# A change to a kernel

A Trainium2 kernel in Tile. Each change is traced through the code before it is run; then its result is given, and at the end why.

## The inputs

From the reference program:

~~~python
D_MODEL = 2048
BATCH = 1
SEQ = 256
DEPTH = 1
MEM_LEN = 256
MLA_HEADS = 8
Q_LORA = 512
KV_LORA = 512
QK_NOPE = 128
QK_ROPE = 64
V_HEAD = 128
ROPE_THETA = 10000.0
MLA_OUT = MLA_HEADS * V_HEAD
CONV_WIDTH = 1024
CONV_K = 3
X_HEADS = 4
X_HEAD_DIM = 256
X_WIDTH = X_HEADS * X_HEAD_DIM
D_FF = 5632
FFN_CONV_K = 3
N_BRANCH = 3
Q_BLOCK = 128
EPS = 1e-6
SPLITS = (Q_LORA, KV_LORA, QK_ROPE, CONV_WIDTH, CONV_WIDTH, CONV_WIDTH, X_WIDTH, N_BRANCH * D_MODEL)
IN_COLS = Q_LORA + KV_LORA + QK_ROPE + 3 * CONV_WIDTH + X_WIDTH + N_BRANCH * D_MODEL
kernel_name = "hybrid_mla_shortconv_memxattn_convffn_encoder"
_drawn_inputs = setup_inputs
def setup_inputs(seed: int = 0) -> dict:
    key = jax.random.key(seed)
    ks = jax.random.split(key, 24)
    L = DEPTH
    f32 = jnp.float32
    def nrm(k, shape, scale):
        return jax.random.normal(k, shape, f32) * scale
    def gain(k, shape):
        return 1.0 + 0.01 * jax.random.normal(k, shape, f32)
    return {
        "x": nrm(ks[0], (BATCH, SEQ, D_MODEL), 1.0),
        "mem": nrm(ks[1], (BATCH, MEM_LEN, D_MODEL), 1.0),
        "positions": jnp.broadcast_to(jnp.arange(SEQ, dtype=jnp.int32), (BATCH, SEQ)),
        "mix_norm": gain(ks[2], (L, D_MODEL)),
        "w_in": nrm(ks[3], (L, D_MODEL, IN_COLS), D_MODEL ** -0.5),
        "q_norm": gain(ks[4], (L, Q_LORA)),
        "w_uq": nrm(ks[5], (L, Q_LORA, MLA_HEADS * (QK_NOPE + QK_ROPE)), Q_LORA ** -0.5),
        "kv_norm": gain(ks[6], (L, KV_LORA)),
        "w_ukv": nrm(ks[7], (L, KV_LORA, MLA_HEADS * (QK_NOPE + V_HEAD)), KV_LORA ** -0.5),
        "w_o_mla": nrm(ks[8], (L, MLA_OUT, D_MODEL), MLA_OUT ** -0.5),
        "conv_w": nrm(ks[9], (L, CONV_K, CONV_WIDTH), CONV_K ** -0.5),
        "w_out_conv": nrm(ks[10], (L, CONV_WIDTH, D_MODEL), CONV_WIDTH ** -0.5),
        "mem_norm": gain(ks[11], (L, D_MODEL)),
        "w_mem_kv": nrm(ks[12], (L, D_MODEL, 2 * X_WIDTH), D_MODEL ** -0.5),
        "w_o_mem": nrm(ks[13], (L, X_WIDTH, D_MODEL), X_WIDTH ** -0.5),
        "gate_bias": nrm(ks[14], (L, N_BRANCH * D_MODEL), 0.01),
        "w_o": nrm(ks[15], (L, D_MODEL, D_MODEL), D_MODEL ** -0.5),
        "ffn_norm": gain(ks[16], (L, D_MODEL)),
        "w_up": nrm(ks[17], (L, D_MODEL, 2 * D_FF), D_MODEL ** -0.5),
        "ffn_conv_w": nrm(ks[18], (L, FFN_CONV_K, 2 * D_FF), FFN_CONV_K ** -0.5),
        "w_down": nrm(ks[19], (L, D_FF, D_MODEL), D_FF ** -0.5),
        "final_norm": gain(ks[20], (D_MODEL,)),
    }
def setup_inputs(seed=0):
    import zlib
    import numpy as np
    out = dict(_drawn_inputs(seed))
    spreads = {}
    factors = {'mix_norm': 5.858,
     'q_norm': 64.0,
     'kv_norm': 64.0,
     'mem_norm': 64.0,
     'gate_bias': 33.803,
     'ffn_norm': 64.0,
     'final_norm': 32.94}
    for name, (base, spread) in spreads.items():
        noise = np.random.default_rng([zlib.crc32(name.encode()), seed]).standard_normal(out[name].shape)
        drawn = base * np.exp(spread * noise) if base else spread * noise
        out[name] = __import__('jax').numpy.asarray(drawn.astype(out[name].dtype))
    for name, factor in factors.items():
        out[name] = (out[name] * factor).astype(out[name].dtype)
    return out
~~~

## The kernel

This version passes the check below.

~~~python
import math
from contextlib import ExitStack
import numpy as np
import concourse.bass as bass
import concourse.tile as tile
from concourse import mybir
from concourse._compat import with_exitstack
from concourse.masks import make_identity
F32 = mybir.dt.float32
F32R = mybir.dt.float32r
I32 = mybir.dt.int32
AF = mybir.ActivationFunctionType
ALU = mybir.AluOpType
AX = mybir.AxisListType
PSUM = bass.MemoryType.PSUM
P = 128
D = 2048
T = 256
KC = D // P
QL = 512
HEADS = 8
NOPE = 128
ROPE = 64
VD = 128
CW = 1024
XH = 4
XD = 256
FF = 5632
NFF = FF // P
NG = 2
GF = NFF // NG
EPS = 1e-6
WB = 2048
COLS = {}
_n = 0
for _name, _w in (
    ("mix", KC), ("mem", KC), ("qn", 4), ("kvn", 4), ("ffn", KC), ("fin", KC),
    ("gb", 3 * KC), ("cw", 3 * 8), ("invf", 1), ("sign", 1),
):
    COLS[_name] = _n
    _n += _w
NCOLS = _n
def _parts(c, bits, n):
    out = []
    for _ in range(n - 1):
        m, e = math.frexp(c)
        part = math.ldexp(round(math.ldexp(m, bits)), e - bits)
        out.append(part)
        c -= part
    out.append(c)
    return [float(np.float32(x)) for x in out]
TWO_PI = 2.0 * math.pi
STEP = 4096.0
COARSE = _parts(TWO_PI * STEP, 7, 5)
FINE = _parts(TWO_PI, 11, 4)
MAGIC = 12582912.0
PI_IN = 3.1415925
@with_exitstack
def tile_kernel(ctx: ExitStack, tc: tile.TileContext, a, out):
    nc = tc.nc
    ctx.enter_context(nc.allow_low_precision(reason="float32r halves hold float32 exactly"))
    const = ctx.enter_context(tc.tile_pool(name="const", bufs=1))
    raws = ctx.enter_context(tc.tile_pool(name="raws", bufs=3))
    his = ctx.enter_context(tc.tile_pool(name="his", bufs=3))
    los = ctx.enter_context(tc.tile_pool(name="los", bufs=2))
    slots = ctx.enter_context(tc.tile_pool(name="slots", bufs=55))
    tmp = ctx.enter_context(tc.tile_pool(name="tmp", bufs=2))
    tiny = ctx.enter_context(tc.tile_pool(name="tiny", bufs=2))
    mmps = ctx.enter_context(tc.tile_pool(name="mmps", bufs=5, space=PSUM))
    atps = ctx.enter_context(tc.tile_pool(name="atps", bufs=3, space=PSUM))
    def f32(ap):
        return ap.bitcast(F32)
    def slot(name, dtype=F32):
        return slots.tile([P, 2 * T], dtype, tag="slot", name=name)
    def half(t, i):
        return t[:, i * T : (i + 1) * T]
    def temp(name):
        tag, bufs = {"hl": ("hl", 2), "t": ("t", 3), "s": ("s", 2), "sq": ("sq", 3)}.get(name, ("w", 8))
        return tmp.tile([P, T], F32, tag=tag, name=name, bufs=bufs)
    cols = const.tile([P, NCOLS], F32, name="cols")
    nc.scalar.dma_start(cols, a["cols"])
    taps = const.tile([P, 6 * NFF], F32, name="taps")
    def col(name, i=0):
        if name == "fcw":
            return taps[:, i : i + 1]
        c = COLS[name] + i
        return cols[:, c : c + 1]
    ident = const.tile([P, P], F32, name="ident")
    make_identity(nc, ident)
    ones = const.tile([P, P], F32, name="ones")
    nc.gpsimd.memset(ones, 1.0)
    mhalf = const.tile([P, 2], F32, name="mhalf")
    nc.gpsimd.memset(mhalf, -0.5)
    def load(src, n=WB, pieces=1):
        raw = raws.tile([P, WB], F32, tag="raw", name="raw")
        w = n // pieces
        for i in range(pieces):
            s = slice(i * w, (i + 1) * w)
            nc.sync.dma_start(raw[:, s], src[:, s])
            yield raw
    def halves(raw, n=WB, pieces=1):
        hi = his.tile([P, WB], F32R, tag="hi", name="hi")
        lo = los.tile([P, WB], F32R, tag="lo", name="lo")
        w = n // pieces
        for i in range(pieces):
            s = slice(i * w, (i + 1) * w)
            nc.scalar.activation(hi[:, s], raw[:, s], AF.Copy)
            nc.vector.tensor_tensor(lo[:, s], raw[:, s], f32(hi[:, s]), op=ALU.subtract)
        return hi, lo
    def block(src, n=WB):
        return halves(next(load(src, n)), n)
    def psum(pool=mmps, tag="mm"):
        return pool.tile([P, 2 * T], F32, tag=tag, name="ps")
    def mm(hi, lo, off, xs):
        ps = psum()
        acc(ps, hi, lo, off, xs, True, True)
        return ps
    def acc(ps, hi, lo, off, xs, first, final):
        n = len(xs)
        for k, x in enumerate(xs):
            s = slice(off + k * P, off + (k + 1) * P)
            start, stop = first and k == 0, final and k == n - 1
            if stop:
                nc.tensor.matmul(ps[:, 0:T], lo[:, s], x[:, 0:T], start=False, stop=False)
                nc.tensor.matmul(ps, hi[:, s], x, start=start, stop=True)
            else:
                nc.tensor.matmul(ps, hi[:, s], x, start=start, stop=False)
                nc.tensor.matmul(ps[:, 0:T], lo[:, s], x[:, 0:T], start=False, stop=False)
    def acc1(ps, hi, lo, off, xs, first, final):
        p1 = ps[:, 0:T]
        n = len(xs)
        for k, x in enumerate(xs):
            s = slice(off + k * P, off + (k + 1) * P)
            start, stop = first and k == 0, final and k == n - 1
            nc.tensor.matmul(p1, hi[:, s], x[:, 0:T], start=start, stop=False)
            nc.tensor.matmul(p1, lo[:, s], x[:, 0:T], start=False, stop=False)
            nc.tensor.matmul(p1, hi[:, s], x[:, T:], start=False, stop=stop)
    def mm1(hi, lo, off, xs):
        ps = psum()
        acc1(ps, hi, lo, off, xs, True, True)
        return ps[:, 0:T]
    def total(ps):
        hl = temp("hl")
        nc.scalar.activation(hl, ps[:, T:], AF.Copy)
        t = temp("t")
        nc.vector.tensor_tensor(t, ps[:, 0:T], hl, op=ALU.add)
        return t
    def split(dst, src, gain=None):
        w = dst.shape[1] // 2
        if gain is None:
            nc.scalar.activation(dst[:, 0:w], src, AF.Copy)
            nc.vector.tensor_tensor(dst[:, w:], src, f32(dst[:, 0:w]), op=ALU.subtract)
        else:
            nc.scalar.activation(dst[:, 0:w], src, AF.Copy, scale=gain)
            nc.vector.scalar_tensor_tensor(
                dst[:, w:], src, gain, f32(dst[:, 0:w]), op0=ALU.mult, op1=ALU.subtract
            )
    def scaled(p1, by, name, gain=None):
        t = temp("t")
        nc.vector.tensor_tensor(t, p1, by, op=ALU.mult)
        d = slot(name, F32R)
        split(d, t, gain)
        return d
    def square_sum(sq, t, first):
        if first:
            nc.scalar.activation(sq, t, AF.Square)
        else:
            s = temp("s")
            nc.scalar.activation(s, t, AF.Square)
            nc.vector.tensor_tensor(sq, sq, s, op=ALU.add)
    def feature_sums(sq):
        ps = atps.tile([P, 2 * T], F32, tag="at", name="psm")
        for h in range(2):
            nc.tensor.matmul(
                ps[:, h : h + 1], sq[:, h * P : (h + 1) * P], ones[:, 0:1], start=True, stop=True
            )
        return ps[:, 0:2]
    def rsqrt(e, name):
        r = const.tile([P, 2], F32, name=name + "r")
        nc.gpsimd.tensor_tensor(r, e, mhalf, op=ALU.pow)
        return r
    def norm_factor(sq, n, name):
        e = tiny.tile([P, 2], F32, tag=name + "e", name=name + "e")
        nc.vector.tensor_scalar(e, feature_sums(sq), 1.0 / n, EPS, op0=ALU.mult, op1=ALU.add)
        return rsqrt(e, name)
    def spread(r, dst=None):
        ps = atps.tile([P, 2 * T], F32, tag="at", name="pss")
        for h in range(2):
            dg = tmp.tile([P, P], F32, tag="dg", name="dg")
            nc.vector.tensor_scalar(dg, ident, r[:, h : h + 1], None, op0=ALU.mult)
            nc.tensor.matmul(ps[:, h * P : (h + 1) * P], ones, dg, start=True, stop=True)
        if dst is None:
            return ps[:, 0:T]
        nc.scalar.activation(dst, ps[:, 0:T], AF.Copy)
        return dst
    class Tokens:
        def __init__(self, src, gain, name):
            self.src, self.gain, self.name = src, gain, name
            self.raw, self.xs = [], []
        def load(self, n):
            i = len(self.raw)
            t = self.raw[-1][0] if i % 2 else slots.tile([P, 2 * T], F32, tag="raw", name="xr", bufs=4)
            o = (i % 2) * T
            nc.sync.dma_start(t[:, o : o + n * T], self.src[:, i * T : (i + n) * T])
            self.raw += [(t, (i + j) % 2) for j in range(n)]
        def split(self, i):
            d = slot(f"{self.name}{i}", F32R)
            split(d, half(*self.raw[i]), col(self.gain, i))
            self.xs.append(d)
        def squares(self):
            sq = temp("sq")
            for i in range(KC):
                square_sum(sq, half(*self.raw[i]), i == 0)
            return sq
    win = iter(range(a["win"].shape[0]))
    def wblock():
        return block(a["win"][next(win)])
    tok = Tokens(a["xT"], "mix", "h")
    xs = tok.xs
    wl = [load(a["wq"][b], pieces=4) for b in range(3)]
    for i in range(4):
        tok.load(1)
        raw = next(wl[0])
        wl[0] = wl[0] if i < 3 else raw
    for b in range(1, 3):
        for i in range(4):
            if i % 2 == 0:
                tok.load(2)
            raw = next(wl[b])
        wl[b] = raw
    for i in range(2):
        tok.load(2)
    first = [psum(atps, "at") for _ in range(2)] + [psum() for _ in range(2)]
    for b in range(4):
        raw = wl[b] if b < 3 else next(load(a["wq"][b]))
        hi, lo = halves(raw, pieces=4)
        for k in range(4 * b, 4 * b + 4):
            tok.split(k)
            for i in range(4):
                acc1(first[i], hi, lo, (4 * (k % 4) + i) * P, [xs[k]], k == 0, k == KC - 1)
    nc.scalar.dma_start(taps, a["taps"])
    rs = norm_factor(tok.squares(), D, "x")
    rsb = spread(rs, const.tile([P, T], F32, name="rsb"))
    rs2 = const.tile([P, 2], F32, name="rs2")
    nc.vector.tensor_tensor(rs2, rs, rs, op=ALU.mult)
    rs2b = const.tile([P, T], F32, name="rs2b")
    nc.vector.tensor_tensor(rs2b, rsb, rsb, op=ALU.mult)
    mem = Tokens(a["memT"], "mem", "m")
    ms = mem.xs
    qx = []
    for i in range(8):
        if i < 4:
            ps = first[i][:, 0:T]
        else:
            ps = mm1(*wblock(), 0, xs)
        qx.append(scaled(ps, rsb, f"qx{i}", XD**-0.5))
        if i >= 4:
            for _ in range(2):
                mem.load(2)
            for k in range(4 * (i - 4), 4 * (i - 3)):
                mem.split(k)
    kx = []
    pend = []
    mb = slot("mb")
    for i in range(8):
        pend.append(mm1(*block(a["wmk"][i]), 0, ms))
        if i == 1:
            rm = norm_factor(mem.squares(), D, "m")
            spread(rm, half(mb, 0))
        if i >= 1:
            for ps in pend:
                kx.append(scaled(ps, half(mb, 0), f"kx{len(kx)}"))
            pend = []
    def values(src, n, nblk, xs, name):
        ps = [psum() for _ in range(2)]
        for b in range(nblk):
            hi, lo = block(src[n * nblk + b])
            for k in range(4):
                x = xs[b * 4 + k]
                s = slice(k * 512, (k + 1) * 512)
                start, stop = b + k == 0, b == nblk - 1 and k == 3
                for h in range(2):
                    xh = x[:, h * P : (h + 1) * P]
                    xl = x[:, T + h * P : T + (h + 1) * P]
                    nc.tensor.matmul(ps[h], xh, hi[:, s], start=start, stop=False)
                    nc.tensor.matmul(ps[h], xh, lo[:, s], start=False, stop=False)
                    nc.tensor.matmul(ps[h], xl, hi[:, s], start=False, stop=stop)
        vs = []
        for h in range(2):
            vh, vl = slot(f"{name}h{n}{h}", F32R), slot(f"{name}l{n}{h}", F32R)
            nc.scalar.activation(vh, ps[h], AF.Copy)
            nc.vector.tensor_tensor(vl, ps[h], f32(vh), op=ALU.subtract)
            vs.append((vh, vl))
        return vs
    vx = [values(a["wmv"], n, 4, ms, "vx") for n in range(2)]
    pos = half(slot("pos", I32), 0)
    nc.scalar.dma_start(pos, a["pos"])
    ang = temp("ang")
    nc.vector.tensor_copy(ang, pos)
    nc.vector.tensor_scalar(ang, ang, col("invf"), None, op0=ALU.mult)
    for unit, parts in ((TWO_PI * STEP, COARSE), (TWO_PI, FINE)):
        n = temp("n")
        nc.vector.tensor_scalar(n, ang, 1.0 / unit, MAGIC, op0=ALU.mult, op1=ALU.add)
        nc.vector.tensor_scalar(n, n, MAGIC, None, op0=ALU.subtract)
        for c in parts:
            nc.vector.scalar_tensor_tensor(ang, n, -c, ang, op0=ALU.mult, op1=ALU.add)
    nc.vector.tensor_scalar(ang, ang, PI_IN, -PI_IN, op0=ALU.min, op1=ALU.max)
    rot = slot("rot")
    cos, sin = half(rot, 0), half(rot, 1)
    neg = temp("neg")
    nc.vector.tensor_scalar(neg, ang, -1.0, None, op0=ALU.mult)
    nc.vector.tensor_tensor(neg, neg, ang, op=ALU.max)
    nc.vector.tensor_scalar(neg, neg, -1.0, math.pi / 2, op0=ALU.mult, op1=ALU.add)
    nc.scalar.activation(sin, ang, AF.Sin)
    nc.scalar.activation(cos, neg, AF.Sin)
    nc.vector.tensor_scalar(sin, sin, col("sign"), None, op0=ALU.mult)
    def rope(x, w):
        sw = slot("sw")
        for q in range(4):
            o = q ^ 1
            nc.scalar.dma_start(
                sw[q * 32 : (q + 1) * 32, 0 : w * T], x[o * 32 : (o + 1) * 32, 0 : w * T]
            )
        for i in range(w):
            nc.vector.tensor_tensor(half(x, i), half(x, i), cos, op=ALU.mult)
            nc.vector.tensor_tensor(half(sw, i), half(sw, i), sin, op=ALU.mult)
            nc.vector.tensor_tensor(half(x, i), half(x, i), half(sw, i), op=ALU.add)
    def attend(terms, row, vslices, name, res):
        ps = atps.tile([P, 2 * T], F32, tag="at", name="pss")
        for h in range(2):
            for i, (q, k, r) in enumerate(terms):
                qh, ql = q[r, h * P : (h + 1) * P], q[r, T + h * P : T + (h + 1) * P]
                kh, kl = k[r, 0:T], k[r, T:]
                nc.tensor.matmul(half(ps, h), qh, kh, start=i == 0, stop=False)
                nc.tensor.matmul(half(ps, h), ql, kh, start=False, stop=False)
                nc.tensor.matmul(half(ps, h), qh, kl, start=False, stop=i == len(terms) - 1)
        nm = tiny.tile([P, 2], F32, tag="nm", name="nm")
        nc.vector.tensor_reduce(
            nm, ps.rearrange("p (h k) -> p h k", h=2), axis=AX.X, op=ALU.max, negate=True
        )
        sm = tiny.tile([P, 2], F32, tag="sm", name="sm")
        p = slot("p")
        for h in range(2):
            nc.scalar.activation(
                half(p, h), half(ps, h), AF.Exp, bias=nm[:, h : h + 1], accum_out=sm[:, h : h + 1]
            )
        rc = tiny.tile([P, 2], F32, tag="rc", name="rc")
        nc.vector.reciprocal(rc, sm)
        for h in range(2):
            nc.vector.scalar_tensor_tensor(
                half(p, h), half(p, h), rc[:, h : h + 1], row, op0=ALU.mult, op1=ALU.mult
            )
        yield
        pst = atps.tile([P, 2 * T], F32, tag="at", name="pst")
        for c in range(2):
            for h in range(2):
                o = c * T + h * P
                nc.tensor.transpose(
                    pst[:, o : o + P], p[:, h * T + c * P : h * T + (c + 1) * P], ident
                )
        ph, pl = slot("ph", F32R), slot("pl", F32R)
        nc.scalar.activation(ph, pst, AF.Copy)
        nc.vector.tensor_tensor(pl, pst, f32(ph), op=ALU.subtract)
        yield
        for j, v in enumerate(vslices):
            po = atps.tile([P, 2 * T], F32, tag="at", name="po")
            for c, (vh, vl) in enumerate(v):
                nc.tensor.matmul(po[:, 0:T], vh, half(ph, c), start=c == 0, stop=False)
                nc.tensor.matmul(po[:, 0:T], vl, half(ph, c), start=False, stop=False)
                nc.tensor.matmul(po[:, 0:T], vh, half(pl, c), start=False, stop=c == 1)
            o = slot(f"{name}{j}", F32R)
            split(o, po[:, 0:T])
            res.append(o)
    every = slice(0, P)
    oa, om = [], []
    kn, qn, qr, vn = {}, {}, {}, {}
    def latent_head(h):
        r = slice(64 * (h % 2), 64 * (h % 2) + 64)
        c = slice((h % 4) * P, (h % 4 + 1) * P)
        return attend(
            [(qn[h], kn[h], every), (qr[h // 2], krs, r)], half(fb, 0),
            [[(vh[:, c], vl[:, c]) for vh, vl in vn[h // 4]]], f"oa{h}_", oa,
        )
    def memory_head(h):
        vsl = []
        for j in range(2):
            c = slice((h % 2) * T + j * P, (h % 2) * T + (j + 1) * P)
            vsl.append([(vh[:, c], vl[:, c]) for vh, vl in vx[h // 2]])
        return attend(
            [(qx[2 * h + i], kx[2 * h + i], every) for i in range(2)], half(mb, 0), vsl,
            f"om{h}_", om,
        )
    flying = []
    def advance(start=None):
        for g in list(flying):
            if next(g, 0) == 0:
                flying.remove(g)
        if start is not None:
            next(start)
            flying.append(start)
    def latent(n, gain, name, heads):
        zs = []
        sq = temp("sq")
        for i in range(n):
            t = temp("t")
            nc.vector.tensor_copy(t, mm1(*wblock(), 0, xs))
            z = slot(f"{name}{i}", F32R)
            split(z, t, col(gain, i))
            zs.append(z)
            square_sum(sq, t, i == 0)
            advance(memory_head(heads.pop(0)) if heads and i % 2 == 1 else None)
        return zs, sq
    heads = list(range(XH))
    zkv, kvsq = latent(4, "kvn", "zkv", heads)
    zq, qsq = latent(4, "qn", "zq", heads)
    advance()
    kr = slot("kr")
    nc.vector.tensor_tensor(half(kr, 0), mm1(*wblock(), 0, xs), rsb, op=ALU.mult)
    rope(kr, 1)
    krs = slot("krs", F32R)
    split(krs, half(kr, 0))
    advance()
    def latent_factor(sq, name, scale):
        e = tiny.tile([P, 2], F32, tag=name + "e", name=name + "e")
        nc.vector.scalar_tensor_tensor(
            e, feature_sums(sq), 1.0 / QL, rs2, op0=ALU.mult, op1=ALU.mult
        )
        nc.vector.tensor_scalar(e, e, EPS, None, op0=ALU.add)
        f = const.tile([P, 2], F32, name=name + "f")
        nc.vector.scalar_tensor_tensor(f, rsqrt(e, name), scale, rs, op0=ALU.mult, op1=ALU.mult)
        return f
    def conv(x, dst, w, wi, wn):
        nc.scalar.activation(dst, x, AF.Copy, scale=col(w, wn + wi))
        nc.vector.scalar_tensor_tensor(
            dst[:, 1:T], x[:, 0 : T - 1], col(w, wi), dst[:, 1:T], op0=ALU.mult, op1=ALU.add
        )
        nc.vector.scalar_tensor_tensor(
            dst[:, 0 : T - 1], x[:, 1:T], col(w, 2 * wn + wi), dst[:, 0 : T - 1],
            op0=ALU.mult, op1=ALU.add,
        )
    yc = []
    def gated_conv():
        for i in range(8):
            v = temp("cv")
            nc.scalar.activation(v, mm1(*wblock(), 0, xs), AF.Copy)
            yield
            nc.vector.tensor_tensor(v, mm1(*wblock(), 0, xs), v, op=ALU.mult)
            nc.vector.tensor_tensor(v, v, rs2b, op=ALU.mult)
            u = temp("u")
            conv(v, u, "cw", i, 8)
            yield
            t = temp("t")
            nc.vector.tensor_tensor(t, mm1(*wblock(), 0, xs), rsb, op=ALU.mult)
            nc.vector.tensor_tensor(u, u, t, op=ALU.mult)
            y = slot(f"yc{i}", F32R)
            split(y, u)
            yc.append(y)
            yield
    def keys(b):
        hi, lo = block(a["wuk"][b])
        for i in range(4):
            kn[4 * b + i] = scaled(mm1(hi, lo, i * 4 * P, zkv), half(fb, 0), f"kn{4 * b + i}")
    def queries(b):
        hi, lo = block(a["wuq"][b])
        for i in range(4):
            qn[4 * b + i] = scaled(mm1(hi, lo, i * 4 * P, zq), half(fb, 1), f"qn{4 * b + i}")
    def rotary_queries():
        hi, lo = block(a["wuq"][2])
        for i in range(2):
            q = slot("qr")
            for j in range(2):
                p1 = mm1(hi, lo, (2 * i + j) * 4 * P, zq)
                nc.vector.tensor_tensor(half(q, j), p1, half(fb, 1), op=ALU.mult)
            rope(q, 2)
            for j in range(2):
                d = slot(f"qr{2 * i + j}", F32R)
                split(d, half(q, j))
                qr[2 * i + j] = d
    gc = gated_conv()
    next(gc)
    fb = slot("fb")
    fkv = latent_factor(kvsq, "kv", 1.0)
    fq = latent_factor(qsq, "q", (NOPE + ROPE) ** -0.5)
    next(gc)
    spread(fkv, half(fb, 0))
    spread(fq, half(fb, 1))
    todo = [None, rotary_queries, lambda: keys(0), lambda: vn.update({0: values(a["wuv"], 0, 1, zkv, "vn")}),
            lambda: queries(0), 0, 1, 2, 3, lambda: keys(1),
            lambda: vn.update({1: values(a["wuv"], 1, 1, zkv, "vn")}), lambda: queries(1),
            4, None, 5, None, 6, None, 7, None, None]
    for job in todo:
        next(gc, None)
        if callable(job):
            job()
            advance()
        else:
            advance(None if job is None else latent_head(job))
    for _ in gc:
        pass
    mg = [slot(f"mg{i}", F32R) for i in range(KC)]
    for pair in range(KC // 2):
        ms_ = [None, None]
        for br, (w, src) in enumerate((("woa", oa), ("woc", yc), ("wom", om))):
            gs = []
            for j in range(2):
                hi, lo = wblock()
                t = total(mm(hi, lo, 0, xs))
                nc.vector.tensor_tensor(t, t, rsb, op=ALU.mult)
                g = temp(f"g{j}")
                nc.scalar.activation(g, t, AF.Sigmoid, bias=col("gb", br * KC + 2 * pair + j))
                gs.append(g)
            hi, lo = block(a[w][pair])
            for j in range(2):
                t = total(mm(hi, lo, j * 8 * P, src))
                if br == 0:
                    ms_[j] = temp(f"mg{j}")
                    nc.vector.tensor_tensor(ms_[j], t, gs[j], op=ALU.mult)
                else:
                    nc.vector.tensor_tensor(t, t, gs[j], op=ALU.mult)
                    nc.vector.tensor_tensor(ms_[j], ms_[j], t, op=ALU.add)
        for j in range(2):
            split(mg[2 * pair + j], ms_[j])
    x2 = [slot(f"xr{i}") for i in range(KC // 2)]
    h2 = []
    fsq = temp("sq")
    for i in range(KC):
        if i % 2 == 0:
            nc.sync.dma_start(x2[i // 2], a["xT"][:, i * T : (i + 2) * T])
        hi, lo = block(a["wo"][i])
        t = total(mm(hi, lo, 0, mg))
        x = half(x2[i // 2], i % 2)
        nc.vector.tensor_tensor(x, x, t, op=ALU.add)
        d = slot(f"h2_{i}", F32R)
        split(d, x, col("ffn", i))
        h2.append(d)
        square_sum(fsq, x, i == 0)
    rfb = []
    def up(c):
        ps = [mm(*block(a["wup"][2 * c + part]), 0, h2) for part in range(2)]
        if not rfb:
            rfb.append(spread(norm_factor(fsq, D, "f"), const.tile([P, T], F32, name="rfb")))
        ab = []
        for part in range(2):
            t = total(ps[part])
            u = temp(f"u{part}")
            nc.vector.tensor_tensor(u, t, rfb[0], op=ALU.mult)
            v = temp(f"v{part}")
            conv(u, v, "fcw", part * NFF + c, 2 * NFF)
            ab.append(v)
        s = temp("si")
        nc.scalar.activation(s, ab[0], AF.Silu)
        nc.vector.tensor_tensor(s, s, ab[1], op=ALU.mult)
        f = slot(f"f{c}", F32R)
        split(f, s)
        return f
    osq = temp("sq")
    olast = temp("s")
    def down(g, fs):
        last = g == NG - 1
        n = len(fs) // 2
        for i in range(KC):
            plain = last and i == KC - 1
            ps = psum()
            for b in range(2):
                hi, lo = block(a["wdn"][(2 * g + b) * KC + i], n=n * P)
                (acc1 if plain else acc)(ps, hi, lo, 0, fs[b * n : (b + 1) * n], b == 0, b == 1)
            t = ps[:, 0:T] if plain else total(ps)
            x = half(x2[i // 2], i % 2)
            nc.vector.tensor_tensor(x, x, t, op=ALU.add)
            if plain:
                nc.scalar.activation(olast, x, AF.Square)
            elif last:
                square_sum(osq, x, i == 0)
            if last:
                nc.scalar.activation(x, x, AF.Copy, scale=col("fin", i))
    ready = []
    for g in range(NG):
        fs = ready + [up(c) for c in range(g * GF + len(ready), (g + 1) * GF)]
        ready = [up((g + 1) * GF)] if g < NG - 1 else []
        down(g, fs)
    e = tiny.tile([P, 2], F32, tag="oe", name="oe")
    for h in range(2):
        ps = atps.tile([P, 2 * T], F32, tag="at", name="psm")
        for i, sq in enumerate((osq, olast)):
            nc.tensor.matmul(
                ps[:, 0:1], sq[:, h * P : (h + 1) * P], ones[:, 0:1], start=i == 0, stop=i == 1
            )
        nc.vector.tensor_scalar(
            e[:, h : h + 1], ps[:, 0:1], 1.0 / D, EPS, op0=ALU.mult, op1=ALU.add
        )
    ob = spread(rsqrt(e, "o"))
    for i in range(KC // 2):
        for j in range(2):
            x = half(x2[i], j)
            nc.vector.tensor_tensor(x, x, ob, op=ALU.mult)
            if i == 0:
                nc.sync.dma_start(out[:, j * T : (j + 1) * T], x)
        if i > 0:
            nc.sync.dma_start(out[:, 2 * i * T : 2 * (i + 1) * T], x2[i])
def _rows(w):
    k, n = w.shape
    return w.reshape(k // P, P, n // P, P).transpose(2, 1, 0, 3)
def _blocks(w, per):
    t = _rows(w)
    n, p, kc, c = t.shape
    return t.reshape(n // per, per, p, kc, c).transpose(0, 2, 1, 3, 4).reshape(n // per, p, -1)
def _wide(w, per):
    k, n = w.shape
    t = w.reshape(k // (P * per), per, P, n // 512, 512).transpose(3, 0, 2, 1, 4)
    return t.reshape(-1, P, per * 512)
def _colmajor(v):
    return np.asarray(v).reshape(-1, P).T
def _layout(x, mem, positions, mix_norm, w_in, q_norm, w_uq, kv_norm, w_ukv, w_o_mla, conv_w,
            w_out_conv, mem_norm, w_mem_kv, w_o_mem, gate_bias, w_o, ffn_norm, w_up, ffn_conv_w,
            w_down, final_norm):
    def feature_major(t):
        return t[0].T.reshape(KC, P, T).transpose(1, 0, 2).reshape(P, KC * T)
    o_kr = 2 * QL
    o_c = o_kr + ROPE
    o_qx = o_c + 3 * CW
    o_g = o_qx + XH * XD
    r = np.arange
    order = [r(o_qx + 4 * P, o_g), r(QL, 2 * QL), r(QL), r(o_kr, o_c), r(o_kr, o_c)]
    for i in range(8):
        order += [o_c + part * CW + i * P + r(P) for part in (0, 2, 1)]
    for pair in range(KC // 2):
        order += [o_g + br * D + 2 * pair * P + r(2 * P) for br in range(3)]
    h = r(HEADS)[:, None]
    nope = (h * (NOPE + ROPE) + r(NOPE)).ravel()
    rot = (h * (NOPE + ROPE) + NOPE + r(ROPE)).ravel()
    keys = (h * (NOPE + VD) + r(NOPE)).ravel()
    vals = (h * (NOPE + VD) + NOPE + r(VD)).ravel()
    inv_freq = (10000.0 ** (-r(0, ROPE, 2) / ROPE)).astype(np.float32)
    sign = np.where(r(P) % 64 < 32, -1.0, 1.0).astype(np.float32)
    cols = [
        _colmajor(mix_norm[0]), _colmajor(mem_norm[0]), _colmajor(q_norm[0]),
        _colmajor(kv_norm[0]), _colmajor(ffn_norm[0]), _colmajor(final_norm),
        _colmajor(gate_bias[0]), _colmajor(conv_w[0]),
        inv_freq[r(P) % 32][:, None], sign[:, None],
    ]
    nb, per = 2 * NG, GF // 2
    dn = w_down[0].reshape(nb, per, P, KC, P).transpose(0, 3, 2, 1, 4).reshape(nb * KC, P, per * P)
    up = _blocks(w_up[0], 1).reshape(2, NFF, P, WB).transpose(1, 0, 2, 3).reshape(2 * NFF, P, WB)
    return {
        "xT": feature_major(x),
        "memT": feature_major(mem),
        "pos": np.broadcast_to(positions[0], (P, T)),
        "cols": np.concatenate(cols, axis=1),
        "taps": _colmajor(ffn_conv_w[0]),
        "wq": _wide(w_in[0][:, o_qx : o_qx + 4 * P], 4),
        "win": _blocks(w_in[0][:, np.concatenate(order)], 1),
        "wmk": _blocks(w_mem_kv[0][:, : XH * XD], 1),
        "wmv": _wide(w_mem_kv[0][:, XH * XD :], 4),
        "wuk": _blocks(w_ukv[0][:, keys], 4),
        "wuv": _wide(w_ukv[0][:, vals], 4),
        "wuq": _blocks(w_uq[0][:, np.concatenate([nope, rot])], 4),
        "woa": _blocks(w_o_mla[0], 2),
        "woc": _blocks(w_out_conv[0], 2),
        "wom": _blocks(w_o_mem[0], 2),
        "wo": _blocks(w_o[0], 1),
        "wup": up,
        "wdn": dn,
    }
def kernel(**inputs):
    import concourse.bacc as _bacc
    from concourse.bass_utils import run_bass_kernel_spmd as _run
    laid = _layout(**{k: np.asarray(v) for k, v in inputs.items()})
    nc = _bacc.Bacc("TRN2", target_bir_lowering=False, num_devices=1)
    arrays, aps = {}, {}
    for name, v in laid.items():
        v = np.ascontiguousarray(v)
        arrays[f"in_{name}"] = v
        aps[name] = nc.dram_tensor(
            f"in_{name}", v.shape, mybir.dt.from_np(v.dtype), kind="ExternalInput"
        ).ap()
    out = nc.dram_tensor("out_0", (P, KC * T), F32, kind="ExternalOutput").ap()
    with tile.TileContext(nc, schedule_with_timeline_sim=True) as tc:
        tile_kernel(tc, aps, out)
    res = _run(nc, [arrays], core_ids=[0]).results[0]["out_0"]
    return np.ascontiguousarray(res.reshape(P, KC, T).transpose(2, 1, 0).reshape(1, T, D))
~~~

## The check

Each version is built for the chip and then run in the instruction-level simulator with its race detector on. The run must end, and the outputs must be finite and agree with the reference within bounds. A version can fail by a data race, a semaphore race, a deadlock, NaN or inf, wrong values, a read of memory that it has not written, or a refusal by the build. The simulator fills memory that was never written with NaN and refuses most reads of bytes that still belong to an earlier tile. Tile gives a tile its slot at its first write; tiles of one tag take their slots in the order in which the code first writes them, while other ready work may be reordered; a deadlock over slots is found when the kernel is built.

## Change 1, to the kernel above

~~~diff
--- before.py
+++ after.py
@@ -50,6 +50,8 @@
     out.append(c)
     return [float(np.float32(x)) for x in out]
 TWO_PI = 2.0 * math.pi
+WAKE = 0
+TAIL = 4
 STEP = 4096.0
 COARSE = _parts(TWO_PI * STEP, 7, 5)
 FINE = _parts(TWO_PI, 11, 4)
@@ -207,17 +209,20 @@
             d = slot(f"{self.name}{i}", F32R)
             split(d, half(*self.raw[i]), col(self.gain, i))
             self.xs.append(d)
-        def squares(self):
-            sq = temp("sq")
-            for i in range(KC):
-                square_sum(sq, half(*self.raw[i]), i == 0)
-            return sq
+    def squares(tok):
+        sq = temp("sq")
+        for i in range(KC):
+            square_sum(sq, half(*tok.raw[i]), i == 0)
+        return sq
     win = iter(range(a["win"].shape[0]))
     def wblock():
         return block(a["win"][next(win)])
+    wake = psum(atps, "at")
+    for i in range(WAKE):
+        nc.tensor.matmul(wake[:, 0:P], ones, ident, start=True, stop=True)
     tok = Tokens(a["xT"], "mix", "h")
     xs = tok.xs
-    wl = [load(a["wq"][b], pieces=4) for b in range(3)]
+    wl = [load(a["wkv"][b], pieces=4) for b in range(3)]
     for i in range(4):
         tok.load(1)
         raw = next(wl[0])
@@ -232,41 +237,52 @@
         tok.load(2)
     first = [psum(atps, "at") for _ in range(2)] + [psum() for _ in range(2)]
     for b in range(4):
-        raw = wl[b] if b < 3 else next(load(a["wq"][b]))
+        raw = wl[b] if b < 3 else next(load(a["wkv"][b]))
         hi, lo = halves(raw, pieces=4)
         for k in range(4 * b, 4 * b + 4):
             tok.split(k)
             for i in range(4):
                 acc1(first[i], hi, lo, (4 * (k % 4) + i) * P, [xs[k]], k == 0, k == KC - 1)
     nc.scalar.dma_start(taps, a["taps"])
-    rs = norm_factor(tok.squares(), D, "x")
-    rsb = spread(rs, const.tile([P, T], F32, name="rsb"))
-    rs2 = const.tile([P, 2], F32, name="rs2")
-    nc.vector.tensor_tensor(rs2, rs, rs, op=ALU.mult)
-    rs2b = const.tile([P, T], F32, name="rs2b")
-    nc.vector.tensor_tensor(rs2b, rsb, rsb, op=ALU.mult)
+    def latent(p1, z, sq, gain, i):
+        split(z, p1, col(gain, i))
+        square_sum(sq, p1, i == 0)
     mem = Tokens(a["memT"], "mem", "m")
     ms = mem.xs
-    qx = []
-    for i in range(8):
-        if i < 4:
-            ps = first[i][:, 0:T]
-        else:
-            ps = mm1(*wblock(), 0, xs)
-        qx.append(scaled(ps, rsb, f"qx{i}", XD**-0.5))
-        if i >= 4:
-            for _ in range(2):
-                mem.load(2)
-            for k in range(4 * (i - 4), 4 * (i - 3)):
-                mem.split(k)
+    zkv = [slot(f"zkv{i}", F32R) for i in range(4)]
+    zq = [slot(f"zq{i}", F32R) for i in range(4)]
+    kvsq, qsq = temp("sq"), temp("sq")
+    for i in range(4):
+        latent(first[i][:, 0:T], zkv[i], kvsq, "kvn", i)
+    for i in range(4):
+        latent(mm1(*wblock(), 0, xs), zq[i], qsq, "qn", i)
+        if i == 0:
+            rs = norm_factor(squares(tok), D, "x")
+            rsb = spread(rs, const.tile([P, T], F32, name="rsb"))
+            rs2 = const.tile([P, 2], F32, name="rs2")
+            nc.vector.tensor_tensor(rs2, rs, rs, op=ALU.mult)
+            rs2b = const.tile([P, T], F32, name="rs2b")
+            nc.vector.tensor_tensor(rs2b, rsb, rsb, op=ALU.mult)
+        for _ in range(2):
+            mem.load(2)
+        for k in range(4 * i, 4 * i + 4):
+            mem.split(k)
+    def latent_factor(sq, name, scale):
+        e = tiny.tile([P, 2], F32, tag=name + "e", name=name + "e")
+        nc.vector.scalar_tensor_tensor(
+            e, feature_sums(sq), 1.0 / QL, rs2, op0=ALU.mult, op1=ALU.mult
+        )
+        nc.vector.tensor_scalar(e, e, EPS, None, op0=ALU.add)
+        f = const.tile([P, 2], F32, name=name + "f")
+        nc.vector.scalar_tensor_tensor(f, rsqrt(e, name), scale, rs, op0=ALU.mult, op1=ALU.mult)
+        return f
     kx = []
     pend = []
     mb = slot("mb")
     for i in range(8):
         pend.append(mm1(*block(a["wmk"][i]), 0, ms))
         if i == 1:
-            rm = norm_factor(mem.squares(), D, "m")
-            spread(rm, half(mb, 0))
+            spread(norm_factor(squares(mem), D, "m"), half(mb, 0))
         if i >= 1:
             for ps in pend:
                 kx.append(scaled(ps, half(mb, 0), f"kx{len(kx)}"))
@@ -292,7 +308,12 @@
             nc.vector.tensor_tensor(vl, ps[h], f32(vh), op=ALU.subtract)
             vs.append((vh, vl))
         return vs
-    vx = [values(a["wmv"], n, 4, ms, "vx") for n in range(2)]
+    vx = []
+    fb = const.tile([P, 2 * T], F32, name="fb")
+    for n in range(2):
+        vx.append(values(a["wmv"], n, 4, ms, "vx"))
+        f = latent_factor(*((kvsq, "kv", 1.0), (qsq, "q", (NOPE + ROPE) ** -0.5))[n])
+        spread(f, half(fb, n))
     pos = half(slot("pos", I32), 0)
     nc.scalar.dma_start(pos, a["pos"])
     ang = temp("ang")
@@ -398,37 +419,33 @@
         if start is not None:
             next(start)
             flying.append(start)
-    def latent(n, gain, name, heads):
-        zs = []
-        sq = temp("sq")
-        for i in range(n):
-            t = temp("t")
-            nc.vector.tensor_copy(t, mm1(*wblock(), 0, xs))
-            z = slot(f"{name}{i}", F32R)
-            split(z, t, col(gain, i))
-            zs.append(z)
-            square_sum(sq, t, i == 0)
-            advance(memory_head(heads.pop(0)) if heads and i % 2 == 1 else None)
-        return zs, sq
-    heads = list(range(XH))
-    zkv, kvsq = latent(4, "kvn", "zkv", heads)
-    zq, qsq = latent(4, "qn", "zq", heads)
-    advance()
-    kr = slot("kr")
-    nc.vector.tensor_tensor(half(kr, 0), mm1(*wblock(), 0, xs), rsb, op=ALU.mult)
-    rope(kr, 1)
-    krs = slot("krs", F32R)
-    split(krs, half(kr, 0))
-    advance()
-    def latent_factor(sq, name, scale):
-        e = tiny.tile([P, 2], F32, tag=name + "e", name=name + "e")
-        nc.vector.scalar_tensor_tensor(
-            e, feature_sums(sq), 1.0 / QL, rs2, op0=ALU.mult, op1=ALU.mult
-        )
-        nc.vector.tensor_scalar(e, e, EPS, None, op0=ALU.add)
-        f = const.tile([P, 2], F32, name=name + "f")
-        nc.vector.scalar_tensor_tensor(f, rsqrt(e, name), scale, rs, op0=ALU.mult, op1=ALU.mult)
-        return f
+    raw = next(load(a["wkr"], KC * ROPE))
+    wk = his.tile([P, WB], F32R, tag="hi", name="wk")
+    wk4 = wk.rearrange("p (k h c) -> p k h c", k=KC, h=2)
+    raw3 = raw[:, 0 : KC * ROPE].rearrange("p (k c) -> p k c", k=KC)
+    nc.scalar.activation(wk4[:, :, 0, :], raw3, AF.Copy)
+    nc.vector.tensor_tensor(wk4[:, :, 1, :], raw3, f32(wk4[:, :, 0, :]), op=ALU.subtract)
+    ps = psum()
+    for k, x in enumerate(xs):
+        nc.tensor.matmul(ps, wk[:, k * P : (k + 1) * P], x, start=k == 0, stop=k == KC - 1)
+    both = total(ps)
+    qx = []
+    for i in range(8):
+        qx.append(scaled(mm1(*wblock(), 0, xs), rsb, f"qx{i}", XD**-0.5))
+        if i == 0:
+            fold = tmp.tile([P, P], F32, tag="dg", name="fold")
+            for h in range(2):
+                nc.vector.tensor_tensor(
+                    fold[:, 64 * h : 64 * h + 64], ident[:, 0:64], ident[:, 64:], op=ALU.add
+                )
+            ps = atps.tile([P, 2 * T], F32, tag="at", name="psk")
+            nc.tensor.matmul(ps[:, 0:T], fold, both, start=True, stop=True)
+            kr = slot("kr")
+            nc.vector.tensor_tensor(half(kr, 0), ps[:, 0:T], rsb, op=ALU.mult)
+            rope(kr, 1)
+            krs = slot("krs", F32R)
+            split(krs, half(kr, 0))
+        advance(memory_head(i // 2) if i % 2 == 1 else None)
     def conv(x, dst, w, wi, wn):
         nc.scalar.activation(dst, x, AF.Copy, scale=col(w, wn + wi))
         nc.vector.scalar_tensor_tensor(
@@ -478,13 +495,8 @@
                 qr[2 * i + j] = d
     gc = gated_conv()
     next(gc)
-    fb = slot("fb")
-    fkv = latent_factor(kvsq, "kv", 1.0)
-    fq = latent_factor(qsq, "q", (NOPE + ROPE) ** -0.5)
-    next(gc)
-    spread(fkv, half(fb, 0))
-    spread(fq, half(fb, 1))
-    todo = [None, rotary_queries, lambda: keys(0), lambda: vn.update({0: values(a["wuv"], 0, 1, zkv, "vn")}),
+    advance()
+    todo = [rotary_queries, lambda: keys(0), lambda: vn.update({0: values(a["wuv"], 0, 1, zkv, "vn")}),
             lambda: queries(0), 0, 1, 2, 3, lambda: keys(1),
             lambda: vn.update({1: values(a["wuv"], 1, 1, zkv, "vn")}), lambda: queries(1),
             4, None, 5, None, 6, None, 7, None, None]
@@ -620,7 +632,7 @@
     o_qx = o_c + 3 * CW
     o_g = o_qx + XH * XD
     r = np.arange
-    order = [r(o_qx + 4 * P, o_g), r(QL, 2 * QL), r(QL), r(o_kr, o_c), r(o_kr, o_c)]
+    order = [r(QL), r(o_qx, o_g)]
     for i in range(8):
         order += [o_c + part * CW + i * P + r(P) for part in (0, 2, 1)]
     for pair in range(KC // 2):
@@ -647,7 +659,8 @@
         "pos": np.broadcast_to(positions[0], (P, T)),
         "cols": np.concatenate(cols, axis=1),
         "taps": _colmajor(ffn_conv_w[0]),
-        "wq": _wide(w_in[0][:, o_qx : o_qx + 4 * P], 4),
+        "wkv": _wide(w_in[0][:, QL : 2 * QL], 4),
+        "wkr": w_in[0][:, o_kr:o_c].reshape(KC, P, ROPE).transpose(1, 0, 2).reshape(P, KC * ROPE),
         "win": _blocks(w_in[0][:, np.concatenate(order)], 1),
         "wmk": _blocks(w_mem_kv[0][:, : XH * XD], 1),
         "wmv": _wide(w_mem_kv[0][:, XH * XD :], 4),
~~~

### Trace

1. Hunks in order.
- Constants `WAKE = 0`, `TAIL = 4`.
- `squares` becomes a free function, tag "sq" (3 bufs).
- `wake` PSUM tile, tag "at"; the first weights come from `a["wkv"]`.
- `first[0..3]` now hold the kv latent. The new `latent(p1, z, sq, gain, i)` reads PSUM directly. `zkv`, `zq`, `kvsq`, `qsq` are made early; `rs`, `rsb`, `rs2`, `rs2b` move into trip i=0; the mem loads move (tag "raw" of `slots`, 4 bufs).
- `latent_factor` moves up; `squares(mem)` is taken in the kx loop.
- `fb` moves to `const`; the factors are computed inside the `values` loop.
- New rotary-key path: `wkr`, `wk` (tag "hi"), `both` (tag "t", 3 bufs), `fold` (tag "dg", 2 bufs). The qx loop moves here and starts the memory heads.
- `todo` loses its leading None; one `advance()` is added.
- Layout: new `order`, `wkv`, `wkr`.

2. `wake`: `range(WAKE)` is empty, so the tile is never written and takes no slot. `TAIL` is unused. Both are inert.

3. Tag "sq", 3 slots. First writes in code order: `kvsq` (latent i=0 on `first[0]`), `qsq` (zq loop, i=0), `squares(tok)` (same trip), `squares(mem)` (kx loop, i==1), later `fsq` and `osq`.
Question: four tiles in three slots, is there a cycle? The tok tile is freed by `feature_sums` inside `norm_factor(squares(tok), D, "x")`, which needs only an "at" bank. `first[0]` and `first[1]` free theirs after `latent`. The mem tile then takes the freed slot, while `kvsq` and `qsq` live until `latent_factor` at n=0 and n=1. The peak is exactly 3.

4. Tag "raw" of `slots`, 4 bufs. `Tokens.load`: `tok.load(1)` four times gives 2 tiles. `load(2)` 2+2+2 times gives 6 more, so 8 tiles for 16 chunks, with `bufs=4`.
Each tile is read by `split` and by `squares`. Tiles 5 to 8 need tiles 1 to 4 released, so the squares of chunks 0 to 7 must run early.
In the old code the tok `sq` tile was the first of its tag, so those squares could be pulled forward as ready work. The new order is traced next.

5. The tok squares tile is now the third "sq" tile by first write. Tiles of one tag are first written in the order the code writes them. The chain of waits:
- `square_sum(sq, half(*tok.raw[0]), True)` in `squares(tok)` is the first write of the tok tile. It comes after the first writes of `kvsq` and `qsq`.
- The first write of `kvsq` is `square_sum(sq, p1, i == 0)` with `p1 = first[0][:, 0:T]`. It reads the accumulation closed at `k == KC - 1`, so it needs `xs[15]`.
- `xs[15]` is written by `tok.split(15)`, which reads `raw[15]`.
- `raw[15]` must be loaded, which needs a slot of tag "raw".

6. The shape and count of those raw tiles, by hand.
- `load(1)`, i=0: new tile A, o=0, entry (A,0).
- i=1: reuses A, o=T.
- i=2, 3: tile B.
- `load(2)` at i=4: tile C, 512 columns, chunks 4 and 5. At i=6: D. At i=8: E, then F, G, H up to chunks 14 and 15.
Eight tiles, with `slots.tile([P, 2 * T], F32, tag="raw", name="xr", bufs=4)`.
E needs A released. A's readers are `split(0)`, `split(1)` and the squares of chunks 0 and 1. A count check: the passing code also has 8 tiles over 4 bufs and a late `tok.squares()` call. That resolves only because its `sq` tile had no earlier tile of the tag, so the Square of chunk 0 was ready as soon as A landed. Its tag "s" temporaries were also the first of their tag.

7. The cycle in the new code:
- The DMA into E (chunks 8, 9) waits for the release of A, or of any of A to D.
- Each release waits for that tile's reads in `squares(tok)`. Chunk 0's Square is the first write of the tok `sq` tile.
- That write is ordered after the first write of `kvsq`, which waits for `first[0]` to finish k=15.
- k=8 to 15 need `xs[8..15]`, which need E to H.
Could B, C or D be released without the tok `sq` tile? Their reads are `nc.scalar.activation(s, t, AF.Square)` into `s = temp("s")`, 2 bufs. Those `s` tiles come in code order after three `s` tiles of `latent` on `first[1..3]`, whose first writes also wait for k=15. So none of A to D can be released, and E never gets a slot. The cycle holds on every schedule and is a deadlock over slots.

8. Remaining places, briefly.
- `latent` on PSUM: `split` has ScalarE Copy with a pointer scale and a VectorE `scalar_tensor_tensor` with one PSUM tensor input. The Trainium skill, PSUM — Partial Sum Buffer, allows VectorE one tensor input from PSUM, so this is legal. Square on ScalarE reads PSUM, also legal.
- Scale: `zkv` and `kvsq` use the unnormalised projection, and `latent_factor` multiplies by `rs2` and `rs`, both written at i==0 before n=0.
- `win` order: `r(QL)` gives 4 blocks for zq, `r(o_qx, o_g)` gives 8 for qx, then 24 conv and 48 gate blocks. The consumers take 4, 8, 24, 48.
- `wkv` has 4 blocks of 4×512 columns; offset `(4*(k%4)+i)*P` picks chunk k and output block i.
- Rotary key: `raw[:, 0:1024]` is loaded and only that range is read. `wk` holds hi in columns 0 to 63 and lo in 64 to 127 of each k. `total` adds the xh and xl halves. `fold[p, c]` is 1 where p%64 == c%64, so both 64-row halves get hi+lo, as the duplicated columns did before.
- `both` in tag "t": the next tile is `scaled` at i=0, then the fold matmul frees `both`; two of three slots.
- `gated_conv` has 24 yields: 1 plus 20 jobs plus the closing loop. Memory head 3 starts at i=7 and ends through the added `advance()` and the one after `rotary_queries`.
- SBUF: `fb` adds 2 KiB per partition to `const`. The sum in bytes: const about 6,000+2,048, raws 24,576, his 24,576, los 16,384, slots 112,640+8,192, tmp 18×1,024+1,024=19,456, roughly 214,000. The exact usable limit and padding are not printed, so this stays open as a possible refusal.

9. Weighing. The slot cycle of steps 5 to 7 is certain under the stated first-write order: the x tiles cannot be recycled until squares run that are queued behind tiles needing all of x. It is found when the kernel is built. The space margin is a possible but unproven competitor. The forecast is a deadlock reported at build.

Verdict before the run: it deadlocks (chance of passing: 7 in 100).

### Result

The version was refused by the build.

~~~text
ValueError: Not enough space for pool "tmp" with 19 kb per partition, max_allocated=0 in MemoryType.SB. There was 17.90625 kb per partition left
  Pool allocated at kernel.py:69
  line 691, in kernel: tile_kernel(tc, aps, out)
~~~

## Trying a fix

The build refuses pool "tmp": it asks for 19 kb, its 18 tiles of 1 kb plus two "dg" tiles of 512 bytes, and 17.90625 kb are left. The change leaves those figures alone, but `fb = const.tile([P, 2 * T], F32, name="fb")` adds 2 kb to `const`; without it 19.90625 kb would be left. A repair must free 1.09375 kb for "tmp" and about 0.5625 kb for the nine "tiny" tags. The old `slot("fb")` frees 2 kb within an already sized tag, without shrinking any buffer. Behind the space fault, the cycle of steps 5 to 7 stands: the squares of `tok` queue in tags "sq" and "s" behind `latent`, which needs all 16 chunks. They must be written before the first `latent` call.

~~~diff
--- before.py
+++ after.py
@@ -250,4 +250,5 @@
     mem = Tokens(a["memT"], "mem", "m")
     ms = mem.xs
+    xsq = squares(tok)
     zkv = [slot(f"zkv{i}", F32R) for i in range(4)]
     zq = [slot(f"zq{i}", F32R) for i in range(4)]
@@ -258,5 +259,5 @@
         latent(mm1(*wblock(), 0, xs), zq[i], qsq, "qn", i)
         if i == 0:
-            rs = norm_factor(squares(tok), D, "x")
+            rs = norm_factor(xsq, D, "x")
             rsb = spread(rs, const.tile([P, T], F32, name="rsb"))
             rs2 = const.tile([P, 2], F32, name="rs2")
@@ -310,5 +311,5 @@
         return vs
     vx = []
-    fb = const.tile([P, 2 * T], F32, name="fb")
+    fb = slot("fb")
     for n in range(2):
         vx.append(values(a["wmv"], n, 4, ms, "vx"))
~~~

The pools return to their passing sizes. Tag "sq" is then written as `xsq`, `kvsq`, `qsq`, and the memory squares reuse the slot of `xsq` once `norm_factor` has read it. The early `fb` costs one slot: 16 h, 8 latents, 16 m, `mb`, 8 kx, 4 vx and `fb` make 54 of 55 before the m tiles go. That narrow margin and the rotary-key path are the remaining risks; the counts favour a pass. Chance of passing: 85 in 100.

The patched version deadlocked.

~~~text
DeadlockException: Deadlock detected!
Tile xr_720 (needed by I-721, InstDMACopy from kernel.py::206) is waiting for a slot of tag 'raw' of pool 'slots' (bufs=4); all of that tag's slots are held by xr_568, xr_570, xr_644, xr_646.
Tile hi_1057 (needed by I-1059, InstActivation from kernel.py::109) is waiting for a slot of tag 'hi' (without tag= or offset=, a tile's tag is its name) of pool 'his' (bufs=3); all of that tag's slots are held by hi_815, hi_870, hi_997.
Tile lo_998 (needed by I-1000, InstTensorTensor from kernel.py::110) is waiting for a slot of tag 'lo' (without tag= or offset=, a tile's tag is its name) of pool 'los' (bufs=2); all of that tag's slots are held by lo_816, lo_871.
[cut]
~~~

### A second try, on top of the first

The space fault is gone; the patch of the slot cycle fell short, and a second cycle shows. By the instruction distances, xr_720 is likely the fifth `mem` tile and the holders the first four, which wait for `squares(mem)`. Its "s" tiles come after that of `latent` at i=3 for zq. There `split` reads `p1` first, on ScalarE and VectorE, and Tile orders two engines on one PSUM bank in code order, so the Square waits for the split. The split writes `zq[3]`, whose "slot" tile comes after m8 to m11; m8 needs xr_720. The hi_ and lo_ tiles are likely wmk blocks waiting for `ms`. The part of the message that is printed has no "s" line, so this chain is likely. `square_sum` must read `p1` first; every `latent` call gets that order.

~~~diff
--- before.py
+++ after.py
@@ -246,6 +246,6 @@
     nc.scalar.dma_start(taps, a["taps"])
     def latent(p1, z, sq, gain, i):
+        square_sum(sq, p1, i == 0)
         split(z, p1, col(gain, i))
-        square_sum(sq, p1, i == 0)
     mem = Tokens(a["memT"], "mem", "m")
     ms = mem.xs
~~~

The last latent Square then needs only its finished projection and an "s" slot, so the memory squares of chunks 0 to 7 can follow, in the "sq" slot that `xsq` leaves. That frees the four raw tiles, xr_720 loads, and m8 to m11 and `zq[3]` come after. The held projection costs one of five "mm" banks. The values stay the same. The cut message may hide another wait. Chance of passing: 84 in 100.

The patched version passed the check.

The run confirms that space and slots now suffice; the patched version was not run on a chip. The patch cures both faults for the check and gives up `fb` in `const`. The `xsq` hunk was never tested alone. "The change leaves those figures alone" holds for 19 kb, not for 17.90625. "They must be written before the first `latent` call" and "`square_sum` must read `p1` first" are too strict: separate tags for the tiles of those squares, space permitting, could also serve. The second try rests on a traced chain: the pass after that swap alone agrees with it, but no printed line shows it.

## Why change 1 failed

A `bufs=1` pool pays in full for each tile with a tag of its own, while a tile in an existing tag, if it is no larger than the tag's largest tile and `bufs` stays, adds no bytes. The Trainium skill, SBUF — State Buffer, gives about 208 KiB per partition after the descriptor scratch, and all pools have to fit in it. Before the change `fb` was one of the 55 slots.

Two slot rules apply once the pools fit. A tile that is to free a slot may not have its last read queued, in the first-write order of another tag, behind work that needs the slot. Two engines that read one PSUM bank of one tile are kept in code order, so a read can wait for a slot that the earlier reader needs for its output. Before the change `tok.squares()` and `mem.squares()` had only each other as predecessors in "sq" and "s", and `latent` came after both, reading an SBUF copy of its projection.

On a chip. The build refuses this version, so no program exists and nothing reaches a chip.

The trace in hindsight. Step 8 reached the place and left it: "roughly 214,000. The exact usable limit and padding are not printed, so this stays open". The skill's figure is about 208 KiB = 212,992 bytes, and the step's own terms add to 213,872. With the const tiles recounted (`cols` 584, `taps` 1,056, `ident` and `ones` 512 each, `rsb`, `rs2b`, `rfb` 1,024 each, `fb` 2,048, ten tiles of 8 bytes) the total is 213,688 unpadded, before `tiny`: still over, and about 211,600 without `fb`.

Step 9 then called space "possible but unproven" and ranked the cycle of steps 5 to 7 first, although the pools are laid out before slots are scheduled. That cycle follows from the stated first-write order, but no run tested it alone, because the first try removed it together with the space fault.

Step 3 let the mem tile take the freed "sq" slot without tracing its "s" tiles, and step 8 asked of `latent` on PSUM only whether each read is legal, not which read waits for the other. Both bear on the second cycle.

To carry over. When a tile moves from a shared slot tag into a `bufs=1` pool and the old pool's `bufs` stays, add all SBUF pools in bytes and compare with about 208 KiB per partition. An overrun of pool space ranks ahead of a slot deadlock, as it was reported first here. When two engines read one PSUM tile, trace the slots that the first reader's output needs.
